# A change to a kernel

A Trainium2 kernel in raw Bass. Each change is traced through the code before it is run; then its result is given, and at the end why.

## The inputs

From the reference program:

~~~python
D_MODEL = 1024
BATCH = 1
SEQ = 512
DEPTH = 1
HEAD_DIM = 64
ATTN_SCALE = HEAD_DIM ** -0.5
QBLK = 128
A_HEADS = 8
A_LATENT = 128
IDX_HEADS = 8
IDX_DIM = 64
IDX_SCALE = (IDX_HEADS * IDX_DIM) ** -0.5
TOPK_MAX = 256
B_HEADS = 4
C_GROUPS = ((128, 1), (512, 4), (2048, 16))
C_HEADS_PER_GROUP = 4
C_HEADS = C_HEADS_PER_GROUP * len(C_GROUPS)
N_BUCKETS = 32
MAX_DISTANCE = 2048
N_BIAS_HEADS = A_HEADS + B_HEADS + C_HEADS
D_FF = -(-8 * D_MODEL // (3 * 256)) * 256
N_BRANCH = 3
IN_SPLITS = (A_HEADS * HEAD_DIM, A_LATENT, IDX_HEADS * IDX_DIM, IDX_DIM, IDX_HEADS,
             B_HEADS * 2 * HEAD_DIM, B_HEADS * 2 * HEAD_DIM, B_HEADS * 2 * HEAD_DIM,
             C_HEADS * HEAD_DIM, C_HEADS * HEAD_DIM, C_HEADS * HEAD_DIM,
             D_MODEL, D_MODEL, D_MODEL)
IN_WIDTH = sum(IN_SPLITS)
EPS = 1e-6
kernel_name = 'hybrid_dsa_diff_dilated_gated_block'
_drawn_inputs = setup_inputs
def setup_inputs(seed: int = 0) -> dict:
    key = jax.random.key(seed)
    ks = jax.random.split(key, 24)
    f32 = jnp.float32
    nrm = lambda k, shape, s: jax.random.normal(k, shape, f32) * s
    gain = lambda k, shape: 1.0 + 0.02 * jax.random.normal(k, shape, f32)
    L, D = DEPTH, D_MODEL
    return {
        'x': nrm(ks[0], (BATCH, SEQ, D), 1.0),
        'c': nrm(ks[1], (BATCH, D), 1.0),
        'w_ada': nrm(ks[2], (L, D, 6 * D), D ** -0.5),
        'b_ada': nrm(ks[3], (L, 6 * D), 0.02),
        'g_norm1': gain(ks[4], (L, D)),
        'w_in': nrm(ks[5], (L, D, IN_WIDTH), D ** -0.5),
        'w_uk': nrm(ks[6], (L, A_HEADS, HEAD_DIM, A_LATENT), HEAD_DIM ** -0.5),
        'w_uv': nrm(ks[7], (L, A_HEADS, A_LATENT, HEAD_DIM), A_LATENT ** -0.5),
        'g_kv': gain(ks[8], (L, A_LATENT)),
        'lam_q1': nrm(ks[9], (L, HEAD_DIM), 0.1),
        'lam_k1': nrm(ks[10], (L, HEAD_DIM), 0.1),
        'lam_q2': nrm(ks[11], (L, HEAD_DIM), 0.1),
        'lam_k2': nrm(ks[12], (L, HEAD_DIM), 0.1),
        'g_subln': gain(ks[13], (L, 2 * HEAD_DIM)),
        'w_branch_a': nrm(ks[14], (L, A_HEADS * HEAD_DIM, D), (A_HEADS * HEAD_DIM) ** -0.5),
        'w_branch_b': nrm(ks[15], (L, B_HEADS * 2 * HEAD_DIM, D), (B_HEADS * 2 * HEAD_DIM) ** -0.5),
        'w_branch_c': nrm(ks[16], (L, C_HEADS_PER_GROUP * HEAD_DIM, D), (C_HEADS_PER_GROUP * HEAD_DIM) ** -0.5),
        'w_out': nrm(ks[17], (L, D, D), D ** -0.5),
        'g_norm2': gain(ks[18], (L, D)),
        'w_gate_up': nrm(ks[19], (L, D, 2 * D_FF), D ** -0.5),
        'w_down': nrm(ks[20], (L, D_FF, D), D_FF ** -0.5),
        'rel_bias': nrm(ks[21], (N_BUCKETS, N_BIAS_HEADS), 0.5),
        'g_final': gain(ks[22], (D,)),
    }
def setup_inputs(seed=0):
    import zlib
    import numpy as np
    out = dict(_drawn_inputs(seed))
    spreads = {}
    factors = {'g_norm1': 4.097,
     'g_kv': 8.0,
     'lam_q1': 22.987,
     'lam_k1': 34.566,
     'lam_k2': 40.128,
     'g_subln': 28.778,
     'g_norm2': 4.641,
     'g_final': 8.138,
     'lam_q2': 8.0}
    for name, (base, spread) in spreads.items():
        noise = np.random.default_rng([zlib.crc32(name.encode()), seed]).standard_normal(out[name].shape)
        drawn = base * np.exp(spread * noise) if base else spread * noise
        out[name] = __import__('jax').numpy.asarray(drawn.astype(out[name].dtype))
    for name, factor in factors.items():
        out[name] = (out[name] * factor).astype(out[name].dtype)
    return out
~~~

## The kernel

This version passes the check below. Parts that the changes do not touch are left out, as marked.

~~~python
from contextlib import ExitStack
import concourse.bass as bass
from concourse import mybir
F32 = mybir.dt.float32
F32R = mybir.dt.float32r
ALU = mybir.AluOpType
ACT = mybir.ActivationFunctionType
P = 128
D = 1024
S = 512
KT = D // P
NBLK = S // P
DH = 64
# ... lines 14 to 16 left out
CW = 256
TOPK = 128
EPS = 1e-6
ATTN_SCALE = DH ** -0.5
# ... lines 21 to 48 left out
    return range(max(transposed_upto(v - 1) + 1, 0), transposed_upto(v) + 1)
def products_at(v):
    return range(max(multiplied_upto(v - 1) + 1, 0), multiplied_upto(v) + 1)
def subs_of(v):
    return [v] if v < MIX_B else [MIX_B + 2 * (v - MIX_B), MIX_B + 2 * (v - MIX_B) + 1]
def mix_of(k):
    return k if k < MIX_B else MIX_B + (k - MIX_B) // 2
def blk_of(v):
    return v // 4 if v < MIX_A else v % 4
def width_of(v):
    if v < MIX_C1:
        return P if v < 4 else 2 * P
# ... lines 61 to 66 stand in the diff
    return (p - 36) // 4 if 36 <= p <= 64 and p % 4 == 0 else None
def ob_at(v):
    return (v - 73) // 4 if 73 <= v <= 85 and (v - 73) % 4 == 0 else None
def dense_at(v):
    if v < MIX_A:
        return ("bqk", v // 4), range(2 * (v % 4), 2 * (v % 4) + 2)
    n, part = divmod(v - MIX_A - 2, 4)
    if 0 <= n < 8 and part < 3:
        return ("bv", n), (range(0, 3), range(3, 6), range(6, 8))[part]
    for n, v0 in enumerate(Z_STEPS):
        if v0 <= v < v0 + 3:
            return ("z", n), (range(0, 3), range(3, 6), range(6, 8))[v - v0]
# ... lines 79 to 85 left out
def attention_tiles():
# ... lines 87 to 90 left out
        if dense_at(v) is not None and 0 in dense_at(v)[1]:
# ... lines 92 to 99 left out
    return {n: TL_ATT + t for t, n in enumerate(names)}
# ... lines 101 to 113 left out
def hybrid_block(nc, a, out):
# ... lines 115 to 119 left out
    with ctx:
        h_hi = place("h_hi", 0, [P, KT, S], F32R)
        h_lo = place("h_lo", 16, [P, KT, S], F32R)
        w_raw = [place(f"w_raw{s}", 32 + 8 * s, [P, KT, CW]) for s in range(2)]
        w_hi = [place(f"w_hi{s}", 48 + 8 * s, [P, KT, CW], F32R) for s in range(2)]
        w_lo = [place(f"w_lo{s}", 64 + 8 * s, [P, KT, CW], F32R) for s in range(2)]
        ident = place("ident", 80, [P, P])
        ones = place("ones", 80.5, [P, P])
        gkv = place("gkv", 81, [P, P])
# ... lines 129 to 131 left out
        junk = [place(f"junk{b}", R + 49 + 4 * b, [P, D]) for b in range(2)]
# ... lines 133 to 142 left out
        aq_T = place("aq_T", R + 0, [P, 4, S])
        kv_T = place("kv_T", R + 8, [P, S])
        kv_nat = place("kv_nat", R + 10, [P, NBLK, P])
# ... lines 146 to 149 left out
        iw_T = place("iw_T", R + 27, [P, S])
        relu_t = [place(f"relu_t{b}", R + at, [P, S]) for b, at in enumerate((21, 23, 29, 31))]
        akv_T = place("akv_T", R + 121.25, [P, S])
        seen = place("seen", R + 101, [P, S])
        cqk = place("cqk", R + 33, [P, 12, S])
        cv = place("cv", R + 57, [P, NBLK, 3 * CW])
# ... lines 156 to 215 left out
        ms_x, rs_x, ms_kv, rs_kv, ms_n, rs_n = (col(4) for _ in range(6))
        ms_b, rs_b, half = col(16), col(16), col(16)
        i_w = col(32)
# ... lines 219 to 224 left out
        tile_ps = [bank("tile_ps0"), bank("tile_ps1")]
        s_ps = [bank("s_ps0"), bank("s_ps1")]
        t_ps = [bank("t_ps0"), bank("t_ps1")]
        o_ps = [bank("o_ps0"), bank("o_ps1")]
# ... lines 229 to 235 left out
        tile_made = [sem("tile_made0"), sem("tile_made1")]
# ... lines 237 to 256 left out
        rows_stored = sem("rows_stored")
# ... lines 258 to 262 left out
        kv_sq = sem("kv_sq")
# ... lines 264 to 267 left out
        pow_in = sem("pow_in")
        pow_out = sem("pow_out")
# ... lines 270 to 275 left out
        akv_t = sem("akv_t")
        kv_norm = sem("kv_norm")
        kvt_made = sem("kvt_made")
        kv_ready = sem("kv_ready")
# ... lines 280 to 284 left out
        idx_relu = sem("idx_relu")
        idx_added = sem("idx_added")
# ... lines 287 to 339 left out
        def wait_tile_made(eng, t, i=0, per=0):
            b, k = use(t, i, per)
            eng.wait_ge(tile_made[b], k + 1)
# ... lines 343 to 346 left out
        def wait_tile_out(eng, t):
            b, k = use(t)
            eng.wait_ge(tile_out[b], k + 1)
# ... lines 350 to 368 left out
        def _(sp):
# ... lines 370 to 406 left out
            sp.wait_ge(akv_t, 1)
# ... lines 408 to 501 left out
        def _(pool):
            pool.memset(ident[:], 0.0).then_inc(pool_seq, 1)
# ... lines 504 to 507 left out
            pool.affine_select(out=ident[:], in_=ident[:], compare_op=ALU.not_equal, fill=1.0, base=0,
# ... lines 509 to 511 left out
            for j, n in enumerate(("lam_q1", "lam_k1", "lam_q2", "lam_k2")):
                pool.dma_start(lamv[:, j, :], a[n].to_broadcast([P, DH])).then_inc(small_in, 16)
            pool.dma_start(gkv[:], a["g_kv"].to_broadcast([P, P])).then_inc(small_in, 16)
# ... lines 515 to 517 left out
            def power(n, dst, src, w):
                pool.wait_ge(pow_in, n)
                pool.tensor_tensor(dst, src, half[:, 0:w], ALU.pow).then_inc(pow_out, 1)
# ... lines 521 to 523 left out
            for r0, n, c0, w, f0 in ((0, 12, ROW_AB, W_AB, FL_AB), (12, 4, ROW_C0, W_C0, FL_C0),
                                     (16, 4, ROW_C1, W_C1, FL_C1), (20, 4, ROW_C2, W_C1, FL_C2)):
                pool.dma_start(row_dram[0, f0:f0 + n * w].rearrange("(n w) -> n w", w=w), brow[r0:r0 + n, c0:c0 + w]) \
                    .then_inc(rows_stored, 16)
            pool.wait_ge(rows_stored, 16 * 4)
            pool.dma_start(rep_dram, row_dram.to_broadcast([P, FL_W])).then_inc(rows_copied, 16)
            power(2, rs_kv, ms_kv, 4)
            def mask_table(v):
# ... lines 532 to 539 left out
                pool.tensor_tensor(tm[v % 2][:, 0:w], table_of(v), score[:, off:off + w], ALU.add) \
                    .then_inc(masked, 1)
            for v in range(MIX_A - 1, MIX_B + 16 + 1):
                if MIX_A <= v + 1 < MIX_B:
                    mask_table(v + 1)
                if MIX_A <= v - 1 < MIX_B:
                    pool.wait_ge(recip_made, v - MIX_A)
                    b = nl_of(v - 1)[0][:, 0:width_of(v - 1)]
                    pool.tensor_scalar(b, b, recip[:, v - 1:v], 1.0, ALU.mult, ALU.mult).then_inc(normed, 1)
                if MIX_B <= v - 1 < N_MIX:
# ... lines 550 to 552 left out
                    pool.tensor_scalar(b, b, recip[:, k:k + 1], neg_lam, ALU.mult, ALU.mult).then_inc(normed, 1)
# ... lines 554 to 557 left out
            def add_squares(m, total, src, made):
                pool.wait_ge(made, m + 1)
                n = 2 + 2 * (total + m)
                if m:
                    pool.tensor_tensor(sq_t[:], src, src, ALU.mult).then_inc(pool_seq, 1)
                    pool.wait_ge(pool_seq, n + 1)
                    pool.tensor_tensor(sq_acc[:], sq_acc[:], sq_t[:], ALU.add).then_inc(pool_seq, 1)
                else:
                    pool.tensor_tensor(sq_acc[:], src, src, ALU.mult).then_inc(pool_seq, 2)
# ... lines 567 to 571 left out
            for kt in range(KT):
# ... lines 573 to 575 left out
                pool.tensor_scalar(n_u[kt % 2][:], n_t[:, kt, :], amp2[:, kt:kt + 1], shift2[:, kt:kt + 1],
                                   ALU.mult, ALU.add).then_inc(n_u_made, 1)
# ... lines 578 to 582 left out
        def _(pe):
            def chunk_ready(n, i=0, per=0):
                s, k = use(n, i, per)
                pe.wait_ge(w_split[s], k + 1)
                return s
            def tile_start(t, i=0, per=0):
                b, k = use(t, i, per)
                if t >= 2:
                    pe.wait_ge(tile_out[b], k)
                return b
            def project(s, t, x_hi, x_lo, kts, m0, mw=P, i=0, per=0, first=True, last=True, ready=None):
                b = tile_start(t, i, per) if first else use(t, i, per)[0]
                for n, (kw, kx) in enumerate(kts):
                    wh, wl = w_hi[s][:, kw, m0:m0 + mw], w_lo[s][:, kw, m0:m0 + mw]
                    start, stop = first and n == 0, last and n == len(kts) - 1
                    if ready is not None:
                        pe.wait_ge(ready, n + 1)
                    pe.matmul(tile_ps[b][0:mw, :], wh, x_hi[:, kx, :], start=start, stop=False)
                    pe.matmul(tile_ps[b][0:mw, :], wh, x_lo[:, kx, :], start=False, stop=False)
                    mm = pe.matmul(tile_ps[b][0:mw, :], wl, x_hi[:, kx, :], start=False, stop=stop)
                if last:
# ... lines 604 to 619 stand in the diff
                    project(s, t + m, *x, kts, m * P, mw[m], i, tper, ready=None if m else ready)
            def mod_columns(sums, n, m0, i=0):
                for m in range(n):
                    mm = pe.matmul(mod_ps[:, bass.ds(m0 + m + 8 * i, 1)], sums[:, m * P:(m + 1) * P], ones[:, 0:1],
                                   start=True, stop=True)
                mm.then_inc(mod_made, 1)
            pe.wait_ge(vec_in, 16 * 6)
            pe.wait_ge(consts, 4)
            pe.transpose(s_ps[0][:, 0:81], prow[0:81, :], ident[0:81, 0:81]).then_inc(pe0, 1)
            pe.wait_ge(oh_in, 32)
            for j in range(3):
                pe.matmul([t_ps[0], t_ps[1], s_ps[1]][j][0:24, :], relb[:, :], onehot[:, j * S:(j + 1) * S],
                          start=True, stop=True).then_inc(pe0, 1)
            pe.wait_ge(x_scaled, NBLK)
            pe.wait_ge(brow_out, 3)
            for kt in range(KT):
                if kt >= 4:
                    pe.wait_ge(xt_read, kt - 3)
                for r in range(NBLK):
                    mm = pe.transpose(xt_bank(kt)[:, r * P:(r + 1) * P], x_nat[:, r, kt * P:(kt + 1) * P], ident[:])
                mm.then_inc(xt_made, 1)
            for g in range(2):
                pe.wait_ge(ada1_added, KT * (g + 1))
                mod_columns(ada1_sum[g], 8, 8 * g)
# ... lines 644 to 670 stand in the diff
                pe.matmul(ps[:, 0:P * (i + 1)], iq_split[:, h, i * P:(i + 1) * P],
# ... lines 672 to 677 stand in the diff
            def turn_values(m):
                wait_tile_out(pe, TL_CV + m)
                if m >= 2:
                    pe.wait_ge(cv_copied, m - 1)
                for r in range(NBLK):
                    mm = pe.transpose(t_ps[m % 2][:, r * P:(r + 1) * P], pt[m % 2][:, r * P:(r + 1) * P], ident[:])
                mm.then_inc(cv_turned, 1)
            s = chunk_ready(12)
            for m in range(2):
                project(s, TL_CV + m, h_hi, h_lo, straight, m * P)
            s = chunk_ready(13)
            project(s, TL_CV + 2, h_hi, h_lo, straight, 0)
            turn_values(0)
            turn_values(1)
            project(s, TL_CV + 3, h_hi, h_lo, straight, P)
# ... lines 693 to 695 left out
            def scores(k):
# ... lines 697 to 710 left out
                elif v < MIX_B:
# ... lines 712 to 714 left out
                    mm = pe.matmul(ps[:, 0:w], qlat[h % 2][:, i * P:(i + 1) * P], kv_T[:, 0:w], start=True, stop=True)
# ... lines 716 to 720 left out
            def transpose_probs(v):
# ... lines 722 to 730 left out
                for j in range(width_of(v) // P):
                    mm = pe.transpose(t_ps[v % 2][:, j * P:(j + 1) * P], src[:, j * P:(j + 1) * P], ident[:])
                mm.then_inc(transposed, 1)
            def times_values(v):
# ... lines 735 to 746 left out
                o, p_t, nj = o_ps[g % 2], pt[v % 2], width_of(v) // P
                for j in range(nj):
                    p_j, flags = p_t[:, j * P:(j + 1) * P], dict(start=j == 0, stop=j == nj - 1)
                    if v < MIX_C1:
                        h, i = v % 4, v // 4
                        mm = pe.matmul(o[:, h * DH:(h + 1) * DH], p_j, cv[:, i + 1 - nj + j, h * DH:(h + 1) * DH],
                                       **flags)
                    elif v < MIX_A:
                        h, r = v % 4, (v - MIX_C1) // 4
                        c0 = CW * (1 + j) + h * DH
                        mm = pe.matmul(o[:, h * DH:(h + 1) * DH], p_j, cv[:, r, c0:c0 + DH], **flags)
                    elif v < MIX_B:
                        i = v % 4
                        mm = pe.matmul(o[:, i * P:(i + 1) * P], kv_nat[:, j, :], p_j, **flags)
# ... lines 761 to 767 left out
            def latent_queries(h):
                b = tile_start(ATT_TILE["qlat", h])
# ... lines 770 to 772 left out
                pe.matmul(tile_ps[b][:], w_uk[d0:d0 + DH, h // 2, :], aq_T[d0:d0 + DH, h // 2, :],
                          start=True, stop=True).then_inc(tile_made[b], 1)
            def up_values(h):
                b = tile_start(ATT_TILE["uv", h])
                pe.wait_ge(olat_in, h + 1)
                pe.matmul(tile_ps[b][0:DH, :], w_uv[:, h, :], olat[:], start=True, stop=True) \
                    .then_inc(tile_made[b], 1)
            def transpose_c(t):
                b = tile_start(ATT_TILE["oc", t])
# ... lines 782 to 784 left out
                mm.then_inc(tile_made[b], 1)
            def transpose_b(h):
# ... lines 787 to 790 left out
                mm.then_inc(tile_made[b], 1)
            def project_z(v):
# ... lines 793 to 795 left out
                project((CH_Z + n // 2) % 2, ATT_TILE["z", n], h_hi, h_lo, [(k, k) for k in kts], n % 2 * P,
                        first=0 in kts, last=KT - 1 in kts)
            def project_b(v):
# ... lines 799 to 802 left out
                if kind == "bqk":
                    project((CH_BQK + n // 2) % 2, t, h_hi, h_lo, [(k, k) for k in kts], n % 2 * P,
                            first=0 in kts, last=KT - 1 in kts)
# ... lines 806 to 808 left out
                for kt in kts:
                    hh, hl = h_hi[:, kt, r * P:(r + 1) * P], h_lo[:, kt, r * P:(r + 1) * P]
# ... lines 811 to 813 left out
                if KT - 1 in kts:
                    mm.then_inc(tile_made[b], 1)
            pe.wait_ge(idx_relu, 24)
            pe.wait_ge(kv_ready, 1)
# ... lines 818 to 866 left out
            for m in range(KT):
                if m % 2 == 0:
                    s = chunk_ready(CH_OUT + m // 2)
                project(s, TL_OUT + m, mg_hi, mg_lo, straight, (m % 2) * P, ready=mg_split if m == 0 else None)
# ... lines 871 to 874 left out
                for r in range(NBLK):
                    mm = pe.transpose(s_ps[m % 2][:, r * P:(r + 1) * P], x_res[:, r, m * P:(m + 1) * P], ident[:])
                mm.then_inc(xr_made, 1)
            def sum_squares(n):
                pe.wait_ge(squared, n)
                for r in range(NBLK):
                    pe.matmul(t_ps[0][:, 8 * r:8 * r + 1], sq_acc[:, r * P:(r + 1) * P], ones[:, 0:1],
                              start=r == 0, stop=False)
                pe.wait_ge(last_sq, n)
                for r in range(NBLK):
                    mm = pe.matmul(t_ps[0][:, 8 * r:8 * r + 1], sq_last[:, r * P:(r + 1) * P], ones[:, 0:1],
# ... lines 886 to 891 left out
            for r in range(NBLK):
                mm = pe.matmul(t_ps[1][:, r * P:(r + 1) * P], ones[:], diag[:, r, :], start=True, stop=True)
            mm.then_inc(rstd_made, 1)
            with pe.Fori(0, 11) as i:
                project_two(CH_GU + 0, TL_GU + 0, i, 2, 4, ready=h2_ready)
                project_two(CH_GU + 1, TL_GU + 2, i, 2, 4)
            pe.wait_ge(f_split, FT)
            for m in range(4):
                for c in range(3):
                    s = chunk_ready(CH_DN + 3 * m + c)
                    kts = [(k, c * KT + k) for k in range(min(KT, FT - c * KT))]
                    for half_ in range(2):
                        mm, _ = project(s, TL_DN + 2 * m + half_, f_hi, f_lo, kts, half_ * P,
                                        first=c == 0, last=c == 2)
                    if c < 2:
                        mm.then_inc(dn_used, 1)
            def untranspose(half_):
                for b in range(NBLK):
                    if half_ == 1 and b == NBLK - 1:
                        pe.wait_ge(o_done[0], 1)
                    for j in range(4):
                        mm = pe.transpose(out_bank(b, half_)[:, j * P:(j + 1) * P],
                                          x2g[:, 4 * half_ + j, b * P:(b + 1) * P], ident[:])
# ... lines 915 to 921 left out
        def _(act):
            def make_hi(n, t_before, i=0, per=0, tper=0, used=None, kt=KT):
                s, k = use(n, i, per)
                act.wait_ge(w_loaded[s], (k + 1) * 16 + (16 if s == 0 and n >= 2 else 0))
                if used is not None:
                    act.wait_ge(dn_used, used)
                elif t_before is not None:
                    wait_tile_made(act, t_before, i, tper)
                nc.scalar.activation(w_hi[s][:, 0:kt, :], w_raw[s][:, 0:kt, :], ACT.Copy).then_inc(w_hi_made[s], 1)
            def evacuate(t, dst, scale=1.0, i=0, per=0, width=S, parts=P):
                wait_tile_made(act, t, i, per)
                b = t % 2
                nc.scalar.activation(dst, tile_ps[b][0:parts, 0:width], ACT.Copy, scale=scale) \
                    .then_inc(tile_out[b], 1)
            act.wait_ge(cols_ready, 1)
            act.activation(c_exp, c_col, ACT.Exp, scale=-1.0).then_inc(c_exp_made, 1)
            for b in range(NBLK):
# ... lines 939 to 942 left out
                act.activation(junk[b % 2][:], x_nat[:, b, :], ACT.Square, scale=D ** -0.5,
                               accum_out=ms_x[:, b:b + 1]).then_inc(x_sq, 1)
            act.wait_ge(pow_out, 1)
            for b in range(NBLK):
                act.activation(x_nat[:, b, :], x_nat[:, b, :], ACT.Copy, scale=rs_x[:, b:b + 1]).then_inc(x_scaled, 1)
            for j, ps in enumerate((t_ps[0], t_ps[1], s_ps[1])):
# ... lines 949 to 953 left out
            make_hi(0, None)
            for kt in range(KT):
                act.wait_ge(h_full_made, kt + 1)
                act.activation(h_hi[:, kt, :], x_T[:, kt, :], ACT.Copy).then_inc(h_hi_made, 1)
            make_hi(1, None)
            act.wait_ge(lam_dot, 1)
            act.activation(lam_e, lam_s, ACT.Exp).then_inc(lam_exped, 1)
            def query_hi(t):
                wait_tile_made(act, t)
                act.activation(iq_split[0:DH, 2 * t, :], tile_ps[t % 2][0:DH, :], ACT.Copy)
                act.activation(iq_split[DH:P, 2 * t + 1, :], tile_ps[t % 2][DH:P, :], ACT.Copy).then_inc(iq_hi_made, 1)
            for t in (0, 1):
                query_hi(t)
            make_hi(2, 1)
            for t in (2, 3):
                query_hi(t)
            make_hi(3, 3)
            evacuate(4, akv_T[:])
            wait_tile_made(act, 5)
            act.activation(ik_hi[0:DH, :], tile_ps[1][0:DH, :], ACT.Copy)
# ... lines 974 to 1000 stand in the diff
                                     tile_ps[t % 2][:].rearrange("p (t r) -> p r t", r=4), ACT.Copy, scale=scale) \
                    .then_inc(tile_out[t % 2], 1)
            for i in range(3):
                for j, scale in enumerate((-ATTN_SCALE, 1.0)):
                    make_hi(CH_CQK + 2 * i + j + 1, TL_CQK + 4 * i + 2 * j - 1)
                    for m in range(2):
                        t, dst = TL_CQK + 4 * i + 2 * j + m, cqk[:, 2 * i + 6 * j + m, :]
                        if i == 0:
                            evacuate(t, dst, scale)
                        else:
                            evacuate_residues(t, dst, scale)
            def copy_turned(m):
                act.wait_ge(cv_turned, m + 1)
                act.activation(cv[:, :, CW + m * P:CW + (m + 1) * P],
                               t_ps[m % 2][:].rearrange("p (r c) -> p r c", r=4), ACT.Copy).then_inc(cv_copied, 1)
            make_hi(13, TL_CV - 1)
# ... lines 1017 to 1019 left out
            make_hi(14, TL_CV + 1)
# ... lines 1021 to 1026 left out
            def exponentials(k):
                act.wait_ge(shifted, k + 1)
                b = nl_of(k)[0][:, 0:width_of(mix_of(k))]
                act.activation(b, b, ACT.Exp, bias=negmax[:, k:k + 1], scale=-1.0,
                               accum_out=expsum[:, k:k + 1]).then_inc(exped, 1)
            def copy_transposed(v):
# ... lines 1033 to 1040 left out
                act.activation(pt[v % 2][:, 0:w], t_ps[v % 2][:, 0:w], ACT.Copy).then_inc(pt_ready, 1)
            def split_hi(name, dst, parts=P, scale=1.0):
                t = ATT_TILE[name]
                wait_tile_made(act, t)
                act.activation(dst, tile_ps[t % 2][0:parts, :], ACT.Copy, scale=scale).then_inc(att_hi, 1)
            for v in range(N_STEP):
                if v and dense_ending_at(v - 1) is not None:
                    kind, n = dense_ending_at(v - 1)
                    if kind == "z":
                        evacuate(ATT_TILE["z", n], z0[:, n, :])
                    elif kind == "bqk":
                        evacuate(ATT_TILE["bqk", n], bqk[:, n // 2 // 2 * 2 + n // 2 % 2 * 4 + n % 2, :],
                                 1.0 if n // 2 % 2 else -ATTN_SCALE)
                    else:
                        evacuate(ATT_TILE["bv", n], bv[:, n % 4, n // 4 * CW:(n // 4 + 1) * CW], width=CW)
# ... lines 1056 to 1065 left out
                if v and chunk_starting_at(v - 1) is not None:
# ... lines 1067 to 1069 left out
                    make_hi(n + 1, before[n] if n in before else ATT_TILE[dense_at(v - 2)[0]],
                            kt=4 if n + 1 == chunk_z(0) + 3 else KT)
                if qlat_at(v) is not None:
                    h = qlat_at(v)
                    evacuate(ATT_TILE["qlat", h], qlat[h % 2][:])
# ... lines 1075 to 1079 left out
                for p in products_at(v):
                    if MIX_A <= p < MIX_B and p % 4 == 3:
# ... lines 1082 to 1085 left out
                        act.activation(olat[:], o_ps[g % 2][:], ACT.Copy).then_inc(olat_in, 1)
                    if MIX_B <= p and p % 4 == 3:
# ... lines 1088 to 1091 left out
                        for i in range(NBLK):
                            act.activation(junk_b[:, i * P:(i + 1) * P], o_ps[g % 2][:, i * P:(i + 1) * P], ACT.Square,
                                           scale=P ** -0.5, accum_out=ms_b[:, 4 * h + i:4 * h + i + 1]) \
# ... lines 1095 to 1098 left out
                if ob_at(v) is not None:
                    split_hi(("ob", ob_at(v)), ob_hi[:, ob_at(v), :], scale=g_sub_s)
# ... lines 1101 to 1137 left out
            for kt in range(KT):
                act.wait_ge(n_made, kt + 1)
                act.activation(h_hi[:, kt, :], n_t[:, kt, :], ACT.Identity, bias=shift2[:, kt:kt + 1],
                               scale=amp2[:, kt:kt + 1]).then_inc(h2_hi_made, 1)
            with act.Fori(0, 11) as i:
                make_hi(CH_GU + 1, TL_GU - 1, i, 2, 4)
                for m in range(2):
# ... lines 1145 to 1147 left out
                    act.activation(silu_t[:, m, :], tile_ps[m][:], ACT.Silu).then_inc(tile_out[m], 1)
                make_hi(CH_GU + 2, TL_GU + 1, i, 2, 4)
# ... lines 1150 to 1153 left out
            for m in range(4):
                for c in range(3):
                    n = CH_DN + 3 * m + c
                    if n + 1 < CH_END:
                        make_hi(n + 1, TL_DN + 2 * m - 1, used=2 * m + c if c else None)
                if m == 0:
                    act.wait_ge(gate2_ready, 1)
                for half_ in range(2):
# ... lines 1162 to 1164 left out
                    evacuate(TL_DN + t, yd_t[half_][:], gate2[:, t:t + 1])
                for half_ in range(2):
                    t = 2 * m + half_
                    act.wait_ge(x2_made, t + 1)
                    act.activation(x2g[:, t, :], x1[:, t, :], ACT.Copy, scale=g_fin[:, t:t + 1]).then_inc(x2g_made, 1)
            act.wait_ge(pow_out, 8)
            for b in range(NBLK):
                act.wait_ge(ot_made[0], b + 1)
                act.activation(o_nat[:, b, 0:512], out_bank(b, 0)[:], ACT.Copy,
                               scale=rs_n[:, b:b + 1]).then_inc(o_done[0], 1)
        @block.vector
        def _(dve):
            steps = [0]
            def link(ins):
                steps[0] += 1
                ins.then_inc(dve_seq, 1)
                dve.wait_ge(dve_seq, steps[0])
            def make_lo(n, i=0, per=0, kt=KT):
                s, k = use(n, i, per)
                dve.wait_ge(w_hi_made[s], k + 1)
                dve.tensor_tensor(w_lo[s][:, 0:kt, :], w_raw[s][:, 0:kt, :], w_hi[s][:, 0:kt, :].bitcast(F32),
                                  ALU.subtract) \
                    .then_inc(w_split[s], 1)
# ... lines 1188 to 1191 left out
            link(dve.tensor_scalar(c_exp, c_exp, 1.0, None, ALU.add))
            link(dve.reciprocal(c_exp, c_exp))
            link(dve.tensor_tensor(c_act, c_exp, c_col, ALU.mult))
            for g in range(2):
                for k in range(KT):
                    n = KT * g + k
                    dve.wait_ge(ada1_in[g][k], 16)
                    if k:
                        dve.wait_ge(ada1_added, n)
                        dve.scalar_tensor_tensor(out=ada1_sum[g][:], in0=ada1[g][k][:], scalar=c_act[:, k:k + 1],
                                                 in1=ada1_sum[g][:], op0=ALU.mult, op1=ALU.add).then_inc(ada1_added, 1)
                    else:
                        dve.tensor_scalar(ada1_sum[g][:], ada1[g][0][:], c_act[:, 0:1], None, ALU.mult) \
                            .then_inc(ada1_added, 1)
                    if n == 1:
                        dve.wait_ge(x_sq, NBLK)
                        dve.tensor_scalar(ms_x, ms_x, EPS, None, ALU.add).then_inc(pow_in, 1)
            make_lo(0)
            dve.wait_ge(mod_made, 2)
            link(dve.tensor_tensor(mod[:, 0:16], mod_ps[:, 0:16], b_ada[:, 0:16], ALU.add))
            link(dve.scalar_tensor_tensor(out=amp1, in0=scale1, scalar=1.0, in1=g_n1, op0=ALU.add, op1=ALU.mult))
            dve.wait_ge(xt_read, KT)
            for kt in range(KT + 1):
                if kt < KT:
                    dve.tensor_scalar(x_T[:, kt, :], x_T[:, kt, :], amp1[:, kt:kt + 1], shift1[:, kt:kt + 1],
                                      ALU.mult, ALU.add).then_inc(h_full_made, 1)
                if kt:
                    k = kt - 1
                    dve.wait_ge(h_hi_made, k + 1)
                    dve.tensor_tensor(h_lo[:, k, :], x_T[:, k, :], h_hi[:, k, :].bitcast(F32), ALU.subtract) \
                        .then_inc(h_ready, 1)
            make_lo(1)
            dve.wait_ge(small_in, 16 * 5)
            for j in range(2):
                ins = dve.tensor_tensor_reduce(out=lamj[:, j, :], in0=lamv[:, 2 * j, :], in1=lamv[:, 2 * j + 1, :],
                                               scale=1.0, scalar=0.0, op0=ALU.mult, op1=ALU.add,
                                               accum_out=lam_s[:, j:j + 1])
            ins.then_inc(lam_dot, 1)
            dve.tensor_scalar(g_sub_s, g_sub, 1.0 - LAM_INIT, None, ALU.mult)
            dve.wait_ge(lam_exped, 1)
            link(dve.tensor_tensor(neg_lam, lam_e[:, 1:2], lam_e[:, 0:1], ALU.subtract))
            dve.tensor_scalar(neg_lam, neg_lam, -LAM_INIT, None, ALU.add)
            def query_lo(t):
                dve.wait_ge(iq_hi_made, t + 1)
                for h, (d0, d1) in ((2 * t, (0, DH)), (2 * t + 1, (DH, 0))):
                    ins = dve.tensor_tensor(iq_split[d1:d1 + DH, h, :], tile_ps[t % 2][d0:d0 + DH, :],
                                            iq_split[d0:d0 + DH, h, :].bitcast(F32), ALU.subtract)
                ins.then_inc(tile_out[t % 2], 1)
            for n in (2, 3):
                query_lo(2 * n - 4)
                query_lo(2 * n - 3)
                make_lo(n)
            dve.wait_ge(ik_hi_made, 1)
            for d1 in (0, DH):
                ins = dve.tensor_tensor(ik_lo[d1:d1 + DH, :], tile_ps[1][0:DH, :], ik_hi[0:DH, :].bitcast(F32),
# ... lines 1247 to 1268 stand in the diff
                dve.wait_ge(idx_relu, n + 1)
                if h:
                    dve.wait_ge(idx_added, n - 2)
# ... lines 1272 to 1277 stand in the diff
                before = {}
                for _ in range(4):
                    for blk in group:
                        c0, w = blocks[blk]
                        if blk in before:
                            dve.wait_ge(topk_seq, before[blk] + per * i)
                            if per:
                                dve.sem_inc(topk_step, 1)
                        dve.max(top8[:, 8 * blk - 8:8 * blk], score[:, c0:c0 + w]).then_inc(topk_seq, 1)
                        n += 1
                        before[blk] = n
                    for blk in group:
                        c0, w = blocks[blk]
                        dve.wait_ge(topk_seq, before[blk] + per * i)
                        if per:
                            dve.sem_inc(topk_step, 1)
                        dve.match_replace(out=score[:, c0:c0 + w], in_to_replace=top8[:, 8 * blk - 8:8 * blk],
                                          in_values=score[:, c0:c0 + w], imm_value=TAKEN).then_inc(topk_seq, 1)
                        n += 1
# ... lines 1297 to 1302 stand in the diff
                select_keys((1, 2), 0, 16, i, 24)
                make_lo(CH_CQK + 2, i, 2)
                select_keys((3,), 16, 8, i, 24)
            make_lo(13)
            select_keys((1, 2), 72, 16)
            make_lo(14)
            select_keys((3,), 88, 8)
            dve.tensor_scalar(score[:], score[:], (TAKEN + UNSEEN) / 2, BIG, ALU.is_gt, ALU.mult) \
                .then_inc(mask_ready, 1)
            def shift(k):
                v = mix_of(k)
                w = width_of(v)
# ... lines 1315 to 1333 left out
                dve.tensor_tensor_reduce(out=b[:, 0:w], in0=s_ps[k % 2][:, 0:w], in1=table, scale=1.0, scalar=3e38,
                                         op0=ALU.add, op1=ALU.min, accum_out=negmax[:, k:k + 1]) \
                    .then_inc(shifted, 1)
            def split_lo(n, name, dst, hi, parts=P, scale=None):
                t = ATT_TILE[name]
                dve.wait_ge(att_hi, n + 1)
                src = tile_ps[t % 2][0:parts, :]
                if scale is None:
                    dve.tensor_tensor(dst, src, hi.bitcast(F32), ALU.subtract).then_inc(tile_out[t % 2], 1)
                else:
                    dve.scalar_tensor_tensor(out=dst, in0=src, scalar=scale, in1=hi.bitcast(F32), op0=ALU.mult,
                                             op1=ALU.subtract).then_inc(tile_out[t % 2], 1)
            n_split = 0
            for v in range(N_STEP):
# ... lines 1348 to 1355 left out
                if v >= 2 and chunk_starting_at(v - 2) is not None:
                    n = chunk_starting_at(v - 2) + 1
                    make_lo(n, kt=4 if n == chunk_z(0) + 3 else KT)
# ... lines 1359 to 1367 left out
                if MIX_B <= v - 1 < N_MIX:
# ... lines 1369 to 1372 left out
                    dve.scalar_tensor_tensor(out=b0, in0=b0, scalar=recip[:, k0:k0 + 1], in1=b1, op0=ALU.mult,
                                             op1=ALU.add).then_inc(mixed, 1)
                for p in products_at(v):
                    if p < MIX_A and p % 4 == 3:
# ... lines 1377 to 1379 left out
                        dve.tensor_copy(dst, o_ps[g % 2][:, 0:CW]).then_inc(o_read[g % 2], 1)
# ... lines 1381 to 1390 left out
                if v == 41:
                    dve.wait_ge(far_in, 16)
                    link(dve.tensor_tensor(by_head(c_den), by_head(negmax[:, 0:16]), far_m, ALU.min))
# ... lines 1394 to 1396 left out
                if v == 43:
                    dve.wait_ge(c_exped, 1)
                    dve.tensor_tensor(c_wgt[:, 0:16], c_exp2[:, 0:16], expsum[:, 0:16], ALU.mult)
                    link(dve.tensor_tensor(by_head(c_wgt[:, 16:32]), by_head(c_exp2[:, 16:32]), far_s, ALU.mult))
                    link(dve.tensor_tensor(c_den, c_wgt[:, 0:16], c_wgt[:, 16:32], ALU.add))
                    link(dve.reciprocal(c_den, c_den))
                    for g in range(2):
                        ins = dve.tensor_tensor(c_wgt[:, 16 * g:16 * g + 16], c_exp2[:, 16 * g:16 * g + 16], c_den,
                                                ALU.mult)
                    link(ins)
                if 43 <= v < 43 + NBLK:
                    b = v - 43
                    for g, o in enumerate((o_near[:, b, :], o_far[:, b, 0:CW])):
                        o_h = o.rearrange("p (h e) -> p h e", e=DH)
                        w_h = c_wgt[:, 16 * g + 4 * b:16 * g + 4 * b + 4].unsqueeze(2).to_broadcast([P, 4, DH])
                        ins = dve.tensor_tensor(o_h, o_h, w_h, ALU.mult)
# ... lines 1413 to 1416 left out
                if v >= 71 and (v - 71) % 4 == 0 and h < B_H:
                    dve.wait_ge(ob_sq, 4 * h + 4)
                    cols4 = ms_b[:, 4 * h:4 * h + 4]
                    dve.tensor_scalar(cols4, cols4, EPS, None, ALU.add).then_inc(pow_in, 1)
                h = (v - 72) // 4
                if v >= 72 and (v - 72) % 4 == 0 and h < B_H:
                    g = MIX_B // 4 + h
                    dve.wait_ge(pow_out, 3 + h)
# ... lines 1425 to 1428 left out
                    for i in range(NBLK):
                        ins = dve.tensor_scalar(olat[:, i * P:(i + 1) * P], o_ps[g % 2][:, i * P:(i + 1) * P],
                                                rs_b[:, 4 * h + i:4 * h + i + 1], None, ALU.mult)
                    ins.then_inc(ob_scaled, 1)
# ... lines 1433 to 1441 left out
            def product(t, dst, gate):
                wait_tile_made(dve, t)
                dve.tensor_tensor(dst, tile_ps[t % 2][:], gate, ALU.mult).then_inc(tile_out[t % 2], 1)
            def add_ada2(n, j):
                b = j % 2
                dve.wait_ge(ada2_in[b], 32 * n + 16 * (j // 2 + 1))
                for k in range(2 * j, 2 * j + 2):
                    if k:
                        dve.wait_ge(ada2_added, 8 * n + k)
                        dve.scalar_tensor_tensor(out=ada2_sum[:], in0=ada2[b][:, k % 2, :], scalar=c_act[:, k:k + 1],
                                                 in1=ada2_sum[:], op0=ALU.mult, op1=ALU.add).then_inc(ada2_added, 1)
# ... lines 1453 to 1462 left out
            def merge_two(g):
                for m in range(2):
                    dve.wait_ge(tile_out[m], use(tile_z(g) + (8 if g else 2) + m)[1] + 1)
                    dve.tensor_tensor(mg[:, m, :], mg[:, m, :], gate_t[:, m, :], ALU.add).then_inc(gate_seq, 1)
            def merge_three(g, t0, gate):
# ... lines 1468 to 1470 left out
                for m in range(2):
                    wait_tile_out(dve, t0 + m)
                    dve.tensor_tensor(mg[:, m, :], mg[:, m, :], gate_t[:, m, :], ALU.add).then_inc(merged, 1)
# ... lines 1474 to 1511 left out
            def add_ada3(k):
                if k % 2 == 0:
                    dve.wait_ge(ada3_in[k // 2], 16)
                if k:
                    dve.wait_ge(ada3_added, k)
                    dve.scalar_tensor_tensor(out=ada3_sum[:], in0=ada3[:, k, :], scalar=c_act[:, k:k + 1],
                                             in1=ada3_sum[:], op0=ALU.mult, op1=ALU.add).then_inc(ada3_added, 1)
# ... lines 1519 to 1521 left out
            for m in range(KT):
# ... lines 1523 to 1529 left out
                dve.tensor_tensor(x1[:, m, :], s_ps[m % 2][:], y_t[m % 2][:], ALU.add).then_inc(x1_made, 1)
            def mean_square(n):
                dve.wait_ge([x1_made, x2_made][n - 1], KT)
                dve.tensor_tensor(sq_last[:], x1[:, KT - 1, :], x1[:, KT - 1, :], ALU.mult).then_inc(last_sq, 1)
                dve.wait_ge(ssq_made, n)
                sums = t_ps[0][:, 0:8 * NBLK].rearrange("p (r e) -> p r e", e=8)[:, :, 0]
                dve.tensor_scalar(ms_n, sums, 1.0 / D, EPS, ALU.mult, ALU.add).then_inc(pow_in, 1)
            mean_square(1)
            dve.wait_ge(pow_out, 7)
            for b in range(NBLK):
                ins = dve.tensor_scalar(diag[:, b, :], ident[:], rs_n[:, b:b + 1], None, ALU.mult)
            ins.then_inc(diag_made, 1)
            dve.wait_ge(rstd_made, 1)
            for kt in range(KT + 2):
                if kt < KT:
                    dve.tensor_tensor(n_t[:, kt, :], x1[:, kt, :], t_ps[1][:], ALU.mult).then_inc(n_made, 1)
# ... lines 1546 to 1552 left out
            dve.tensor_tensor(mod[:, 40:48], mod_ps[:, 40:48], b_ada[:, 40:48], ALU.add).then_inc(gate2_ready, 1)
# ... lines 1554 to 1567 left out
            for m in range(4):
# ... lines 1569 to 1571 left out
                for half_ in range(2):
                    t = 2 * m + half_
                    wait_tile_out(dve, TL_DN + t)
                    dve.tensor_tensor(x1[:, t, :], x1[:, t, :], yd_t[half_][:], ALU.add).then_inc(x2_made, 1)
            mean_square(2)
            dve.wait_ge(pow_out, 8)
            for b in range(NBLK):
                dve.wait_ge(ot_made[1], b + 1)
                dve.tensor_scalar(o_nat[:, b, 512:1024], out_bank(b, 1)[:], rs_n[:, b:b + 1], None,
                                  ALU.mult).then_inc(o_done[1], 1)
# ... lines 1582 to 1619 left out
~~~

## The check

Each version is built for the chip and then run in the instruction-level simulator with its race detector on. The run must end, and the outputs must be finite and agree with the reference within bounds. A version can fail by a data race, a semaphore race, a deadlock, NaN or inf, wrong values, a read of memory that it has not written, or a refusal by the build. The simulator fills memory that was never written with NaN and refuses most reads of bytes that still belong to an earlier tile.

## Change 1, to the kernel above

~~~diff
--- before.py
+++ after.py
@@ -61,6 +61,8 @@
     if v < MIX_A:
         return 2 * P
     return P * (v % 4 + 1)
+def index_steps(t):
+    return range(4 * (t - 7), 4 * (t - 7) + 4) if t < 10 else range(12 + 3 * (t - 10), 15 + 3 * (t - 10))
 def qlat_at(v):
     return (v - 30) // 4 if 30 <= v < 62 and (v - 30) % 4 == 0 else None
 def uv_after(p):
@@ -604,16 +606,6 @@
                     mm.then_inc(tile_made[b], 1)
                 return mm, b
             straight = [(k, k) for k in range(KT)]
-            def project_values(n, t):
-                s = chunk_ready(n)
-                for r in range(NBLK):
-                    b = tile_start(t + r)
-                    for kt in range(KT):
-                        hh, hl = h_hi[:, kt, r * P:(r + 1) * P], h_lo[:, kt, r * P:(r + 1) * P]
-                        pe.matmul(tile_ps[b][:, 0:CW], hh, w_hi[s][:, kt, :], start=kt == 0, stop=False)
-                        pe.matmul(tile_ps[b][:, 0:CW], hh, w_lo[s][:, kt, :], start=False, stop=False)
-                        mm = pe.matmul(tile_ps[b][:, 0:CW], hl, w_hi[s][:, kt, :], start=False, stop=kt == KT - 1)
-                    mm.then_inc(tile_made[b], 1)
             def project_two(n, t, i=0, per=0, tper=0, mw=(P, P), x=(h_hi, h_lo), kts=straight, ready=None):
                 s = chunk_ready(n, i, per)
                 for m in range(2):
@@ -644,27 +636,8 @@
             project_two(0, 0, ready=h_ready)
             project_two(1, 2)
             project_two(2, 4, mw=(P, 72))
-            project_two(3, 6)
-            project_two(4, 8)
-            wait_tile_out(pe, 4)
-            for r in range(NBLK):
-                mm = pe.transpose(t_ps[0][:, r * P:(r + 1) * P], akv_T[:, r * P:(r + 1) * P], ident[:])
-            mm.then_inc(akv_t, 1)
-            wait_tile_out(pe, 5)
-            for r in range(NBLK):
-                mm = pe.transpose(t_ps[1][:, 8 * r:8 * r + 8], iw_T[64:72, r * P:(r + 1) * P], ident[64:72, 64:72])
-            mm.then_inc(akv_t, 1)
-            project_values(5, 10)
-            pe.wait_ge(kv_norm, 1)
-            for r in range(NBLK):
-                mm = pe.transpose(t_ps[0][:, r * P:(r + 1) * P], kv_nat[:, r, :], ident[:])
-            mm.then_inc(kvt_made, 1)
-            wait_tile_out(pe, 2)
-            wait_tile_out(pe, 3)
-            for n in range(24):
+            def index_scores(n):
                 h, i = n // 3, n % 3 + 1
-                if n == 2:
-                    pe.wait_ge(kv_ready, 1)
                 if n >= 4:
                     pe.wait_ge(idx_relu, n - 3)
                 ps = [s_ps[0], s_ps[1], t_ps[0], t_ps[1]][n % 4]
@@ -672,6 +645,38 @@
                           ik_hi[:, 0:P * (i + 1)], start=True, stop=False)
                 pe.matmul(ps[:, 0:P * (i + 1)], iq_split[:, h, i * P:(i + 1) * P],
                           ik_lo[:, 0:P * (i + 1)], start=False, stop=True).then_inc(idx_made, 1)
+            s = chunk_ready(3)
+            project(s, 6, h_hi, h_lo, straight, 0)
+            wait_tile_out(pe, 5)
+            for r in range(NBLK):
+                mm = pe.transpose(o_ps[0][:, 8 * r:8 * r + 8], iw_T[64:72, r * P:(r + 1) * P], ident[64:72, 64:72])
+            mm.then_inc(akv_t, 1)
+            wait_tile_out(pe, 4)
+            for r in range(NBLK):
+                mm = pe.transpose(o_ps[1][:, r * P:(r + 1) * P], akv_T[:, r * P:(r + 1) * P], ident[:])
+            mm.then_inc(akv_t, 1)
+            for t in (7, 8, 9):
+                if t == 8:
+                    s = chunk_ready(4)
+                for q, n in enumerate(index_steps(t)):
+                    project(s, t, h_hi, h_lo, straight[2 * q:2 * q + 2], t % 2 * P, first=q == 0, last=q == 3)
+                    index_scores(n)
+            s = chunk_ready(5)
+            for r in range(NBLK):
+                b = tile_start(10 + r)
+                for q, n in enumerate(index_steps(10 + r)):
+                    for kt in (range(0, 3), range(3, 6), range(6, 8))[q]:
+                        hh, hl = h_hi[:, kt, r * P:(r + 1) * P], h_lo[:, kt, r * P:(r + 1) * P]
+                        pe.matmul(tile_ps[b][:, 0:CW], hh, w_hi[s][:, kt, :], start=kt == 0, stop=False)
+                        pe.matmul(tile_ps[b][:, 0:CW], hh, w_lo[s][:, kt, :], start=False, stop=False)
+                        mm = pe.matmul(tile_ps[b][:, 0:CW], hl, w_hi[s][:, kt, :], start=False, stop=kt == KT - 1)
+                    if q == 2:
+                        mm.then_inc(tile_made[b], 1)
+                    index_scores(n)
+            pe.wait_ge(kv_norm, 1)
+            for r in range(NBLK):
+                mm = pe.transpose(o_ps[1][:, r * P:(r + 1) * P], kv_nat[:, r, :], ident[:])
+            mm.then_inc(kvt_made, 1)
             with pe.Fori(0, 3) as i:
                 for j in range(2):
                     project_two(CH_CQK + j, TL_CQK + 2 * j, i, 2, 4)
@@ -974,27 +979,33 @@
             act.activation(ik_hi[DH:P, :], tile_ps[1][0:DH, :], ACT.Copy)
             act.activation(iw_T[64:72, :], tile_ps[1][64:72, :], ACT.Copy, scale=IDX_SCALE).then_inc(ik_hi_made, 1)
             make_hi(4, 5)
-            for t in (6, 7):
-                evacuate(t, aq_T[:, t - 6, :], -ATTN_SCALE)
-            make_hi(5, 7)
-            for t in (8, 9):
-                evacuate(t, aq_T[:, t - 6, :], -ATTN_SCALE)
-            act.wait_ge(akv_t, 1)
-            for b in range(NBLK):
-                blk = slice(b * P, (b + 1) * P)
-                act.activation(junk[0][:, blk], t_ps[0][:, blk], ACT.Square, scale=P ** -0.5,
-                               accum_out=ms_kv[:, b:b + 1]).then_inc(kv_sq, 1)
-            make_hi(6, 9)
-            act.wait_ge(rows_stored, 16 * 4)
-            for r in range(NBLK):
-                evacuate(10 + r, cv[:, r, 0:CW], width=CW)
-            for n in range(24):
+            def index_relu(n):
                 w = P * (n % 3 + 2)
                 act.wait_ge(idx_made, n + 1)
                 if n >= 4:
                     act.wait_ge(idx_added, n - 3)
                 act.activation(relu_t[n % 4][:, 0:w], [s_ps[0], s_ps[1], t_ps[0], t_ps[1]][n % 4][:, 0:w], ACT.Relu) \
                     .then_inc(idx_relu, 1)
+            evacuate(6, aq_T[:, 0, :], -ATTN_SCALE)
+            for t in (7, 8, 9):
+                for n in index_steps(t)[0:3]:
+                    index_relu(n)
+                evacuate(t, aq_T[:, t - 6, :], -ATTN_SCALE)
+                index_relu(index_steps(t)[3])
+                if t == 7:
+                    make_hi(5, 7)
+            act.wait_ge(akv_t, 2)
+            for b in range(NBLK):
+                blk = slice(b * P, (b + 1) * P)
+                act.activation(junk[0][:, blk], o_ps[1][:, blk], ACT.Square, scale=P ** -0.5,
+                               accum_out=ms_kv[:, b:b + 1]).then_inc(kv_sq, 1)
+            make_hi(6, 9)
+            act.wait_ge(rows_stored, 16 * 4)
+            for r in range(NBLK):
+                for n in index_steps(10 + r)[0:2]:
+                    index_relu(n)
+                evacuate(10 + r, cv[:, r, 0:CW], width=CW)
+                index_relu(index_steps(10 + r)[2])
             def evacuate_residues(t, dst, scale=1.0):
                 wait_tile_made(act, t)
                 nc.scalar.activation(dst.rearrange("p (r t) -> p r t", r=4),
@@ -1247,22 +1258,11 @@
                                         ALU.subtract)
             ins.then_inc(tile_out[1], 1)
             make_lo(4)
-            make_lo(5)
-            dve.wait_ge(akv_t, 2)
-            dve.tensor_copy(i_w, t_ps[1][:, 0:32])
-            dve.wait_ge(kv_sq, NBLK)
-            dve.tensor_scalar(ms_kv, ms_kv, EPS, None, ALU.add).then_inc(pow_in, 1)
-            dve.wait_ge(pow_out, 2)
-            for b in range(NBLK):
-                ins = dve.scalar_tensor_tensor(out=kv_nat[:, b, :], in0=t_ps[0][:, b * P:(b + 1) * P],
-                                               scalar=rs_kv[:, b:b + 1], in1=gkv[:], op0=ALU.mult, op1=ALU.mult)
-            ins.then_inc(kv_norm, 1)
-            make_lo(6)
-            dve.wait_ge(kvt_made, 1)
-            dve.tensor_copy(kv_T[:], t_ps[0][:]).then_inc(kv_ready, 1)
+            dve.wait_ge(akv_t, 1)
+            dve.tensor_copy(i_w, o_ps[0][:, 0:32])
             dve.wait_ge(seen_made, 1)
             blocks = {i: (P * i * (i + 1) // 2 - P, P * (i + 1)) for i in (1, 2, 3)}
-            for n in range(24):
+            def index_add(n):
                 h, i = n // 3, n % 3 + 1
                 c0, w = blocks[i]
                 acc = score[:, c0:c0 + w]
@@ -1272,6 +1272,22 @@
                 dve.scalar_tensor_tensor(out=acc, in0=relu_t[n % 4][:, 0:w], scalar=i_w[:, 8 * i + h:8 * i + h + 1],
                                          in1=acc if h else seen[:, S - w:S], op0=ALU.mult, op1=ALU.add) \
                     .then_inc(idx_added, 1)
+            for n in range(24):
+                index_add(n)
+                if n == 4:
+                    make_lo(5)
+                if n == 12:
+                    dve.wait_ge(kv_sq, NBLK)
+                    dve.tensor_scalar(ms_kv, ms_kv, EPS, None, ALU.add).then_inc(pow_in, 1)
+                if n == 13:
+                    make_lo(6)
+                if n == 17:
+                    dve.wait_ge(pow_out, 2)
+                    for b in range(NBLK):
+                        ins = dve.scalar_tensor_tensor(out=kv_nat[:, b, :], in0=o_ps[1][:, b * P:(b + 1) * P],
+                                                       scalar=rs_kv[:, b:b + 1], in1=gkv[:], op0=ALU.mult,
+                                                       op1=ALU.mult)
+                    ins.then_inc(kv_norm, 1)
             dve.wait_ge(idx_added, 24)
             def select_keys(group, done, n_ops, i=0, per=0):
                 n = done
@@ -1297,6 +1313,8 @@
                         before[blk] = n
                 assert n == done + n_ops
                 dve.wait_ge(topk_seq, n + per * i)
+            dve.wait_ge(kvt_made, 1)
+            dve.tensor_copy(kv_T[:], o_ps[1][:]).then_inc(kv_ready, 1)
             assert TOPK == 8 * 4 * (3 + 1)
             with dve.Fori(0, 3) as i:
                 make_lo(CH_CQK + 1, i, 2)
~~~

### Trace

1. Hunks in order.
- `index_steps(t)` is new: tiles 7, 8, 9 take steps 0-3, 4-7, 8-11; tiles 10..13 take 12-14, 15-17, 18-20, 21-23.
- PE: `project_values` goes.
- PE: `project_two(3, 6)` and `project_two(4, 8)` go, with the waits on tiles 2 and 3 and the `kv_ready` wait at n == 2. Index products become `index_scores(n)`, interleaved with tiles 7..13. The iw turn goes to `o_ps[0]` as `akv_t` 1, the akv turn to `o_ps[1]` as `akv_t` 2, and the kv_nat turn to `o_ps[1]`.
- ACT: 24 ReLUs interleave with the evacuations; the squares read `o_ps[1]` after `akv_t` 2.
- DVE: the `i_w` copy moves to right after `make_lo(4)`. `index_add` loops with `make_lo(5)`, the `ms_kv` step, `make_lo(6)` and the norm at n = 4, 12, 13, 17.
- DVE: the `kv_T` copy moves after step 24.

2. Step coverage. 3 x 4 + 4 x 3 = 24, each n once and ascending on PE, ACT and DVE. For tile 7, q = 0..3 gives `straight[0:2]` to `straight[6:8]`, with first at q = 0 and last at q = 3. For tile 10, kt ranges 0-2, 3-5, 6-7 cover eight, and `tile_made` rises once at q == 2, after the mm of kt 7. The counts agree.

3. Are iq_split and ik ready at `index_scores(0)` without the removed waits on tiles 2 and 3? It follows part of tile 7. `tile_start(6)` needs the third `tile_out[0]` (tiles 0, 2, 4) and `tile_start(7)` the third `tile_out[1]` (tiles 1, 3, 5). Tile 5's increment sits on the last `ik_lo` write, after `query_lo(3)`. Each lo half waited for `iq_hi_made`, and `ik_hi`/`iw_T` for `ik_hi_made`. Those tile waits carry the removed ones.

4. Index banks `s_ps[0]`, `s_ps[1]`, `t_ps[0]`, `t_ps[1]` at n = 0..3. The akv and iw turns left the t banks, so the removed `kv_ready` guard protects nothing there now. Earlier relative-bias contents were read before `brow_out` 3, which PE awaited; x-transpose contents were read before `h_ready`, since DVE waits `xt_read` KT first. At n = 4, `idx_relu` 1 frees `s_ps[0]`; at n = 23, `idx_relu` 20 frees n = 19's bank. Index groups and projections use separate banks, so an open `tile_ps` accumulation survives the interleaving.

5. `o_ps[1]`: PE writes akv, ACT squares it (`akv_t` 2), DVE waits `kv_sq` 4 at n = 12 and reads the bank at n = 17, then raises `kv_norm`. PE overwrites only after `kv_norm`, and DVE copies after `kvt_made`. Attention starts behind `pe.wait_ge(kv_ready, 1)`, which also follows the `o_ps[0]` read on DVE. The bank handovers are ordered.

6. Is there a cycle?
- PE at n = 4 needs only ReLU 0.
- ACT at n = 4 needs add 0, which needs ReLU 0, `akv_t` 1 and `seen_made`.
- ACT `make_hi(5, 7)` comes after ReLU 3. DVE `make_lo(5)` comes after add 4, whose product PE issues within tile 8 using chunk 4, already split. Chunk 5 is needed only from tile 10.
- DVE at n = 12 needs the squares, which follow ReLU 11. PE step 12 needs chunk 5, split after add 4.
- `make_lo(6)` after add 13 needs ACT's `make_hi(6, 9)`, issued before ReLU 12.
- `pow_out` 2 at n = 17 needs `pow_in` 2 and the pool's store wait, both independent of later adds.

No cycle appears in the printed lines.

7. The `i_w` columns. The writer is `dve.tensor_copy(i_w, o_ps[0][:, 0:32])`, with no `.then_inc`. The reader in `index_add(0)` has `scalar=i_w[:, 8 * i + h:8 * i + h + 1]`, i = 1, h = 0, so column 8. Is there a semaphore between them? The lines between are `dve.wait_ge(seen_made, 1)` and, for n = 0, `dve.wait_ge(idx_relu, 1)`. The `idx_added` wait applies only if h is nonzero. `idx_relu` 1 comes from ReLU 0, hence from PE product 0, which waits on DVE events up to tile 5's out and the chunk 3 split; both precede the copy. ACT's earlier work has no edge from the copy either. `seen_made`'s writer is unprinted, but nothing printed lets it observe a copy that increments nothing, and the next DVE increment after the copy is `idx_added` 1 itself.

8. Does DVE queue order suffice? The Trainium skill's VectorE page says the pipeline drain does not make a same-engine read-after-write safe, and that a per-partition scalar operand written by the previous op was read stale in every trial without a semaphore. Both intervening waits are sequencer work, so no DVE op stands between. The kernel uses `link` for this very case (`amp1`, `c_exp`), plus self-waits on `ada1_added`, `topk_seq` and `idx_added`. In the old order the copy was followed by the `kv_norm` increment, and `kvt_made` returned from PE to DVE, so a completed-later event covered it. The move removed that chain. Steps 1 and 2 read columns 16 and 24 equally bare. The finding is an unordered write and read of `i_w`.

9. Accumulators in `index_add`: add 3 waits `idx_added` 1, covering add 0 on block 1; add 23 waits `idx_added` 21, covering add 20. `relu_t` reuse at n = 4 waits `idx_added` 1. The new neighbours do not touch `score`. This part keeps its order.

10. `sp.wait_ge(akv_t, 1)` is unchanged, while count 1 now means the iw turn only. If the transfer behind it overwrites `akv_T`, it could race PE's akv turn. The deciding lines after it are left out, so this stays open.

11. ReLUs 0-11 and their `score` writes now run ahead of the `rows_stored` wait. The addresses of `brow` and `score` are left out, so no overlap can be shown. `o_ps` operands are F32 transposes with matching shapes, and each DVE op has one PSUM tensor input at most, which is legal.

12. Weighing. The `i_w` hazard is visible in printed code and holds on every schedule, at the first `index_add`. The `akv_t` renumbering is a second possible race. Everything else traced is ordered. The forecast is that the race detector reports a data race, most likely between the `i_w` copy and `index_add(0)`.

Verdict before the run: it fails with a data race (chance of passing: 9 in 100).

### Result

The version failed with a data race.

~~~text
RaceCondition: Single-core race (core 0)
READ(cst_60) without proper synchronization with prior op WRITE(cst_60) which is DVE instruction #63, but this READ is only synchronized with DVE instructions through #61.
Prior Instruction I-6042 : DVE TensorCopy wait:S[akv_t]>=1 out=[dt.float32@cst_60_set+234:[[768, 128], [1, 32]]] in=[dt.float32@o_ps0_set:[[512, 128], [1, 32]]] 
Current Instruction I-6045 : DVE TensorScalarPtr wait:S[idx_relu]>=1 out=[dt.float32@score_92_set:[[1152, 128], [1, 256]]] in=[dt.float32@relu_t0_97_set:[[512, 128], [1, 256]], dt.float32@cst_60_set+242:[[768, 128], [1, 1]], dt.float32@seen_102_set+256:[[512, 128], [1, 256]]] op0=AluOpType.mult reverse0=False op1=AluOpType.add reverse1=False apply_transpose=False is_tensor_scalar_addr=False is_scalar_tensor_tensor=True is_tensor_tensor_scan=False negate_second_output=False  update:S[idx_added]++1
~~~

## Trying a fix

Step 7 found it: TensorCopy I-6042, DVE #63, writes `i_w`; I-6045 reads `cst_60` at 242, column 8, covered only through #61. A completion wait, `link`, cures all three groups. `akv_T` turns at count 2, so SP's count (step 10) moves too.

~~~diff
--- before.py
+++ after.py
@@ -407,5 +407,5 @@
             sp.wait_ge(idx_made, 24)
             sp.dma_start(w_uk[:], a["w_uk"][0].rearrange("(t two) d c -> (two d) t c", two=2)).then_inc(wu_in, 16)
-            sp.wait_ge(akv_t, 1)
+            sp.wait_ge(akv_t, 2)
             sp.dma_start(w_uv[:], a["w_uv"][0].rearrange("h c e -> c h e")).then_inc(wu_in, 16)
             def branch_cols(name, g):
@@ -1260,5 +1260,5 @@
             make_lo(4)
             dve.wait_ge(akv_t, 1)
-            dve.tensor_copy(i_w, o_ps[0][:, 0:32])
+            link(dve.tensor_copy(i_w, o_ps[0][:, 0:32]))
             dve.wait_ge(seen_made, 1)
             blocks = {i: (P * i * (i + 1) // 2 - P, P * (i + 1)) for i in (1, 2, 3)}
~~~

`link` gives the copy an increment and makes DVE wait for it before any `index_add`, so every `i_w` read is ordered. SP's count 2 follows both turns and needs nothing new from SP, so no cycle is expected. The risks are a left-out user of `dve_seq` with a fixed count, and an overlap of early ReLU or `score` writes with memory that `rows_stored` used to guard. The second could be a race hidden by the first. Chance of passing: 72 in 100.

The patched version passed the check.

The run confirms the `link` hunk: it cures the race and keeps the interleaving, though DVE now stops for the copy before `seen_made`. SP's count of 2 was not tested alone, and it was not needed. The patch's context shows `sp.wait_ge(idx_made, 24)` before it, and PE raises `idx_made` to 24 only after both turns, so the `w_uv` transfer was already ordered after them. PE's two turns complete in program order, so the second increment of `akv_t` is also safe for a wait at count 1. No hidden race from the early ReLUs or `score` writes appeared; the patched version was not run on a chip.

## Why change 1 failed

The deciding rule comes from the message, and the Trainium skill's VectorE page backs it for the chip: a same-engine read needs a completed write, which queue order does not give. Before the change two round trips stood between copy and first add: `pow_in` to `pow_out` 2, and `kv_norm` to `kvt_made`. The `idx_relu` wait may outlast the copy, yet nothing guarantees it, so a chip could read stale weights (not run).

The trace in hindsight. The forecast was right, by the right cause; steps 7 and 8 decided it, and both hold. Step 8 leaves out the earlier round trip through `pow_in` and `pow_out`. Step 12's "holds on every schedule" is true of the missing order; it does not show that a stale read happens on every schedule.

The patched version keeps the early ReLUs, so the doubt of step 11 is settled for the check. The doubt of step 10 was no fault, and neither was the "second possible race" of step 12: the wait for `idx_made` 24, printed only with the patch, comes before the `w_uv` transfer and covers PE's akv turn. Step 10 looked for the deciding lines after the `akv_t` wait, but the deciding line stands before it. Both doubts had rested on left-out lines.

To carry over. When a change moves DVE work forward, check each write without an increment, such as a `[P, 1]` scalar source, for the completion wait, direct or by a round trip through another engine, that used to order it before its first reader on the same engine.
